# A change to a kernel

A Trainium2 kernel in raw Bass. Each change is traced through the code before it is run; then its result is given, and at the end why.

## The inputs

From the reference program:

~~~python
D_MODEL = 1024
BATCH = 1
SEQ = 256
DEPTH = 2
N_MEM = 256
HEAD_DIM = 64
N_MEM_HEADS = 4
MEM_WIDTH = N_MEM_HEADS * HEAD_DIM
CONV_WIDTH = D_MODEL - MEM_WIDTH
CONV_K = 3
N_Q_HEADS = CONV_WIDTH // HEAD_DIM
N_KV_HEADS = 4
GROUP = N_Q_HEADS // N_KV_HEADS
Q_WIDTH = N_Q_HEADS * HEAD_DIM
KV_WIDTH = N_KV_HEADS * HEAD_DIM
A_PROJ = 3 * CONV_WIDTH + MEM_WIDTH
B_PROJ = Q_WIDTH + MEM_WIDTH
WINDOW = 128
BLOCK = 128
REL_BUCKETS = 32
REL_MAX_DIST = 128
D_FF = ((8 * D_MODEL + 3 * 256 - 1) // (3 * 256)) * 256
N_A = DEPTH // 2
N_B = DEPTH - N_A
EPS = 1e-5
N_MIXERS = 2
N_ML_LAYERS = (DEPTH + 1) // 2
N_NSA_LAYERS = DEPTH // 2
RMS_EPS = 1e-6
LN_EPS = 1e-6
NEG_INF = -1e30
ML_INNER = 2 * D_MODEL
ML_HEADS = 4
ML_DH = ML_INNER // ML_HEADS
ML_CONV = 4
ML_QKV_BLK = 4
ML_NBLK = ML_INNER // ML_QKV_BLK
ML_CHUNK = 64
NSA_HEADS = 16
NSA_GROUPS = 4
NSA_HPG = NSA_HEADS // NSA_GROUPS
NSA_DK = 64
NSA_DV = 64
NSA_INNER = NSA_HEADS * NSA_DV
ROPE_DIM = NSA_DK // 4
def setup_inputs(seed=0):
    out = dict(first_inputs(seed))
    for name, value in second_inputs(seed + 1).items():
        if name != "x":
            out[name + "_2"] = value
    return out
def setup_inputs(seed=0):
    import zlib
    import numpy as np
    out = dict(_drawn_inputs(seed))
    spreads = {}
    factors = {'kv_norm': 3.934,
     'b_sinks': 6.75,
     'mem_norm': 7.967,
     'ml_conv_b_2': 3.077,
     'ml_ln_w_2': 5.395,
     'ml_skip_2': 8.0,
     'nsa_norm_2': 8.0,
     'nsa_b_gate_2': 8.0,
     'nsa_cmp_pe_2': 4.659,
     'final_norm_2': 2.957}
    for name, (base, spread) in spreads.items():
        noise = np.random.default_rng([zlib.crc32(name.encode()), seed]).standard_normal(out[name].shape)
        drawn = base * np.exp(spread * noise) if base else spread * noise
        out[name] = __import__('jax').numpy.asarray(drawn.astype(out[name].dtype))
    for name, factor in factors.items():
        out[name] = (out[name] * factor).astype(out[name].dtype)
    return out
~~~

## The kernel

This version passes the check below. Parts that the changes do not touch are left out, as marked.

~~~python
from contextlib import ExitStack
import numpy as np
import concourse.bass as bass
from concourse import mybir
F32 = mybir.dt.float32
F32R = mybir.dt.float32r
ALU = mybir.AluOpType
ACT = mybir.ActivationFunctionType
AX_X = mybir.AxisListType.X
P = 128
T = 256
D = 1024
KC = D // P
HD = 64
CONV_CH = 6
DFF = 2816
FC = DFF // P
# ... lines 18 to 21 left out
ML_HEADS = 4
ML_CH = 16
# ... lines 24 to 70 left out
FFN_ORDER = [("gu", 0, j) for j in range(4)] + [e for g in range(FG) for e in (
    [("gu", g + 1, j) for j in range(4)] if g + 1 < FG else []) + [("out", 2 * g), ("out", 2 * g + 1)]]
OUT_ORDER = [("out", k) for k in range(KC)]
# ... lines 74 to 82 left out
PB_OUT = _plan(OUT_ORDER, [])
PF1 = _plan(FFN_ORDER, [])
Z_EARLY = (ML_CH - 2, ML_CH - 1)
# ... lines 86 to 92 left out
PM = _plan([("x", c) for c in range(3)] + [("z", c) for c in Z_EARLY] + [("x", c) for c in range(3, ML_CH)]
# ... lines 94 to 108 left out
Y_B = Y_FFN0 + FG
Y_FFN1 = Y_B + 8
# ... lines 111 to 113 left out
S_FFN0, S_FFN1, S_ML = 0, FC, 2 * FC
# ... lines 115 to 118 left out
(Q_A, Q_FFN0, Q_KV, Q_FFN1, Q_FINAL1, Q_ML, Q_NSA, Q_FINAL2) = range(8)
ROW_A, ROW_KV, ROW_ML, ROW_NSA = range(4)
def swa_head(i):
    c, par = i // 2, i % 2
    return 3 * (2 * (c // 3) + par) + c % 3
# ... lines 124 to 130 stand in the diff
            return ctx.enter_context(nc.semaphore(name))
        base = (nc.sbuf_base + 63) // 64 * 64
        room = nc.sbuf_usable_end - base
# ... lines 134 to 139 left out
        def place(name, at, shape, dt=F32):
            return nc.alloc_sbuf_tensor_at(name, shape, dt, offset=base + at)
        def own(name, shape, dt=F32):
            n = int(np.prod(shape[1:])) * 4
            return place(name, region(n), shape, dt)
# ... lines 145 to 148 left out
        hxa_at = region(16384)
        hxa = place("hxa", hxa_at, [P, KC, 2, T], F32R)
        xsq_at = region(8192)
# ... lines 152 to 159 stand in the diff
        cols = own("cols", [P, NCOLS])
        ident = own("ident", [P, P])
        ones = own("ones", [P, P])
        causal = own("causal", [P, P])
        rope = own("rope", [P, 2, T])
        perm = own("perm", [P, P])
        sel4 = own("sel4", [4, 4, P])
        w2 = own("w2", [P, 2, HD])
# ... lines 168 to 176 left out
        nmax = own("nmax", [P, 2, 6])
        sums = own("sums", [P, 3, 6])
        coef = own("coef", [P, 3, 6])
# ... lines 180 to 186 stand in the diff
        B = region(16384)
        C = region(17792)
        Dr = region(16384)
        E = region(16384)
        F = region(12 * 384 * 4)
# ... lines 192 to 196 left out
        gatew = place("gatew", E + 13824, [P, KC, 48])
# ... lines 198 to 209 left out
        x0T = place("x0T", F, [P, KC, T])
        prob = place("prob", C, [P, 3, 800])
        pT = place("pT", C + 9600, [P, 2, 1024])
# ... lines 213 to 226 stand in the diff
        g_n = place("g_n", A + 2048, [4, T])
        g_e = place("g_e", A + 3072, [4, T])
        g_F = place("g_F", A + 4096, [4, T])
# ... lines 230 to 236 left out
        h_t = place("h_t", A + 8192 + 7168, [P, T])
        h_sq = place("h_sq", F, [P, 4, T])
        h_w = place("h_w", F + 4096, [P, 2, 512])
# ... lines 240 to 246 stand in the diff
        blk = place("blk", F, [P, 2, 16, 4, NCMP])
        zs = place("zs", F + 8192, [P, 8, T])
        nq = place("nq", Dr, [P, 8, T])
# ... lines 250 to 269 left out
        ps = ctx.enter_context(nc.psum_tensor("ps", [P, 8, 512], F32))
        def col(name, i=0, n=1, rows=slice(0, P)):
            if name == "final1*ml":
                return gain2[:, i:i + 1]
            a = COLS[name][0] + i
            return cols[rows, a:a + n]
# ... lines 276 to 284 stand in the diff
            sem(n) for n in ("consts_set", "gain2_ready", "gw_ready", "bias_ready"))
        x_ready, sq_ready, sq_added, sq_summed, sumsq_ready, std_ready, rms_ready, rrow_turned = (
            sem(n) for n in ("x_ready", "sq_ready", "sq_added", "sq_summed", "sumsq_ready", "std_ready",
                             "rms_ready", "rrow_turned"))
        x_turned, ssq_ready, std2_ready, rt2_ready, diag_ready, rrow_made, rrow_ready, x1_ready, out_ready = (
            sem(n) for n in ("x_turned", "ssq_ready", "std2_ready", "rt2_ready", "diag_ready", "rrow_made",
                             "rrow_ready", "x1_ready", "out_ready"))
        xg_ready, ms_ready = sem("xg_ready"), sem("ms_ready")
        hi_ready, lo_ready = sem("hi_ready"), sem("lo_ready")
        swamask_landed = sem("swamask_landed")
        silu_ready, prod_ready, yhi_ready, y_ready, acc_done = (
            sem(n) for n in ("silu_ready", "prod_ready", "yhi_ready", "y_ready", "acc_done"))
        gu_done, h_ready, h_turned = (sem(n) for n in ("gu_done", "h_ready", "h_turned"))
        scores_ready, rowmax_ready, exp_ready, coef_ready, probs_ready, probs2_ready = (
# ... lines 299 to 309 stand in the diff
        ml_scored, ml_rows_made, ml_rows_copied, ml_log_decayed, ml_decayed, ml_masked, ml_weighed, v_centred = (
            sem(n) for n in ("ml_scored", "ml_rows_made", "ml_rows_copied", "ml_log_decayed", "ml_decayed",
                             "ml_masked", "ml_weighed", "v_centred"))
        ml_summed, ml_den_ready, ml_squared, ml_sq_summed, ml_var_ready, ml_std_ready, ml_normed, ml_done = (
            sem(n) for n in ("ml_summed", "ml_den_ready", "ml_squared", "ml_sq_summed", "ml_var_ready",
                             "ml_std_ready", "ml_normed", "ml_done"))
        q_turned, rt_ready, q_cos, q_roped = (sem(n) for n in ("q_turned", "rt_ready", "q_cos", "q_roped"))
        n_scored, n_max, n_cmax, n_exp, n_cexp, n_coef, n_sel, n_win, n_cmp, n_turned, n_copied, n_out, n_zeroed = (
            sem(n) for n in ("n_scored", "n_max", "n_cmax", "n_exp", "n_cexp", "n_coef", "n_sel", "n_win", "n_cmp",
                             "n_turned", "n_copied", "n_out", "n_zeroed"))
        glog_done, glog_copied, glog_turned, glog_ready, gexp_ready = (
            sem(n) for n in ("glog_done", "glog_copied", "glog_turned", "glog_ready", "gexp_ready"))
        blk_ready, h1_sum, h1_ready, cmp_sum, cmp_ready = (
            sem(n) for n in ("blk_ready", "h1_sum", "h1_ready", "cmp_sum", "cmp_ready"))
        z_tanh, z_silu = (sem(n) for n in ("z_tanh", "z_silu"))
        dve_chain, act_chain, out_stored = sem("dve_chain"), sem("act_chain"), sem("out_stored")
        def z_of(c):
            if c < 2:
                return zpre[:, c, :]
            return zlo[:, c, :] if c < 8 else zhi[:, c - 8, :]
# ... lines 330 to 337 left out
        class Chain:
            def __init__(self, eng, s):
                self.eng, self.sem, self.n = eng, s, 0
            def __call__(self, ins):
                ins.then_inc(self.sem, 1)
                self.n += 1
                self.eng.wait_ge(self.sem, self.n)
        block = ctx.enter_context(nc.Block())
        @block.sync
        def _(sp):
            sp.dma_start(raw[:, 0, :], stream[0]).then_inc(landed[0], 16)
            sp.dma_start(cols[:], cols_d).then_inc(cols_landed, 16)
            for u in range(1, RAW):
                sp.dma_start(raw[:, u % RAW, :], stream[u]).then_inc(landed[u % RAW], 16)
            def load(u, s):
                sp.wait_ge(wl_ready, u - RAW + 1)
                sp.dma_start(raw[:, s % RAW, :], stream[u]).then_inc(landed[s % RAW], 16)
            load(RAW, RAW)
            sp.dma_start(ident[:], ident_d).then_inc(ident_landed, 16)
            sp.dma_start(x[:], x_d).then_inc(x_landed, 16)
            load(RAW + 1, RAW + 1)
            sp.dma_start(mem[:], memT).then_inc(mem_landed, 16)
# ... lines 360 to 371 left out
        def _(pe):
# ... lines 373 to 378 left out
            def project_to(u, s, bank, free, hx, first=None):
                if free is not None:
                    pe.wait_ge(proj_taken, free)
# ... lines 382 to 390 left out
            def project_tokens(c, hx):
                if c.free:
                    pe.wait_ge(proj_taken, c.free)
# ... lines 394 to 532 left out
            def ffn(plan, f, rnd, y0, hs):
# ... lines 534 to 561 left out
                def group(g, i=None):
# ... lines 563 to 570 left out
                    pe.wait_ge(y_ready, at(y0 + g + 1, 2))
# ... lines 572 to 586 left out
            for j, e in enumerate(A_PRE):
# ... lines 588 to 597 left out
                if e[0] == "V":
                    pe.wait_ge(ident_landed, 16)
# ... lines 600 to 602 left out
            pe.wait_ge(consts_landed, 16 * 6)
# ... lines 604 to 609 left out
            project(PB["q", 0], hxa, 32)
            project(PB["q", 1], hxa)
# ... lines 612 to 641 stand in the diff
                elif c < ML_CH + 2:
                    project(PM["z", c - ML_CH], hxa)
                if c == 2:
# ... lines 645 to 667 stand in the diff
                if h >= 1:
# ... lines 669 to 674 stand in the diff
            pe.matmul(ps[0:36, 3, 0:T], gsel[:], gq[:], start=True, stop=True).then_inc(gsum_ready, 1)
            ml_scores(1)
            project(PM["z", 2], hxa)
            pe.wait_ge(g_ready, 1)
            for st in range(2):
# ... lines 680 to 686 stand in the diff
                pe.wait_ge(ml_weighed, h + 1)
                pe.wait_ge(v_centred, h + 1)
# ... lines 689 to 717 left out
            for h in range(ML_HEADS):
# ... lines 719 to 725 left out
                if h == ML_HEADS - 1:
                    pe.wait_ge(proj_taken, PM["z", Z_LATE - 1].n + 1)
# ... lines 728 to 730 left out
            def rope_turn(r, bank, at):
                e = (("ks", 0), ("ks", 1), ("kw", 0), ("kw", 1))[r] if r < 4 else ("q", r - 4)
                pe.wait_ge(proj_taken, PN[e].n + 1)
                if 2 <= r < 6:
                    pe.wait_ge(q_roped, r - 1)
                src = (ks[:, 0, :], ks[:, 1, :], kw[:, 0, :], kw[:, 1, :])[r] if r < 4 else nq[:, r - 4, :]
                pe.matmul(ps[:, bank, at:at + T], perm[:], src, start=True, stop=True).then_inc(q_turned, 1)
# ... lines 738 to 762 left out
            for j, e in enumerate(N_PRE):
# ... lines 764 to 769 left out
                if j == 2:
                    pe.wait_ge(w1_landed, 16)
# ... lines 772 to 889 left out
        def _(act):
            link = Chain(act, act_chain)
# ... lines 892 to 924 left out
            def highs(hx, gain, turned, banks, lows=None):
                for b in range(4):
# ... lines 927 to 929 left out
                    for k in (2 * b, 2 * b + 1):
                        act.activation(hx[:, k, 0, :], ps[:, banks[b], k % 2 * T:k % 2 * T + T], ACT.Copy,
                                       scale=col(gain, k)).then_inc(hi_ready, 1)
# ... lines 933 to 951 left out
            def exps(t):
# ... lines 953 to 958 left out
                def one(dst, src, j):
                    return act.activation(prob[:, t % 3, dst], src, ACT.Exp, bias=nmax[:, b, j:j + 1],
                                          accum_out=sums[:, t % 3, j:j + 1])
# ... lines 962 to 985 left out
            def ffn(plan, f, q, s0, y0, rnd, gain):
                u0 = plan["gu", 0, 0]
                def ahead_at(u, i):
                    v = u + AHEAD
                    if i is None:
                        split(v)
                        return
                    act.wait_ge(unit_done, 12 * i + (v - RING + 1))
                    act.wait_ge(landed[v % RAW], 64 * i + 16 * (v // RAW + 1))
                    act.activation(wh[:, v % RING, :], raw[:, v % RAW, :], ACT.Copy).then_inc(wh_ready, 1)
                def group(g, i=None):
                    def at(n, per):
                        return n if i is None else per * i + n
                    bank = 4 + 2 * (g % 2)
                    a = u0 + 3 + 6 * g
                    for t in range(2):
                        if t == 0:
                            act.wait_ge(gu_done, at(FG * f + g + 1, 2))
                        else:
                            act.wait_ge(unit_done, at((u0 + 6 * g + 2) if g else u0 + 4, 12))
                        act.activation(f_s[:, t, :], ps[:, bank + t, 0:T], ACT.Silu, scale=rt2[:, q, t:t + 1])\
                            .then_inc(silu_ready, 1)
                    ahead_at(a, i)
                    if g + 1 < FG:
                        ahead_at(a + 1, i)
                        ahead_at(a + 2, i)
                    act.wait_ge(h_turned, at(FG * f + g + 1, 2))
                    act.activation(y[:, 2 * (g % 2):2 * (g % 2) + 2, 0, :],
                                   ps[:, bank, :].rearrange("p (c t) -> p c t", c=2), ACT.Copy).then_inc(yhi_ready, 1)
                    for n in range(3, 6) if g + 1 < FG else ():
                        ahead_at(a + n, i)
                square_sum(q, 0, rnd)
                highs(hxa, gain, rnd, TURNED)
                ahead(u0)
                square_sum(q, 1, rnd)
                root2(q, 0)
                ahead(u0 + 1)
                ahead(u0 + 2)
                act.wait_ge(rt2_ready, q + 1)
                group(0)
                with act.Fori(0, (FG - 3) // 2) as i:
                    group(1, i)
                    group(2, i)
                group(FG - 2)
                group(FG - 1)
                ahead(u0 + 6 * FG - 2)
            for p in range(4):
                act.dma_start(x0T[:, 2 * p:2 * p + 2, :], xT[:, 2 * p:2 * p + 2, :]).then_inc(xT_landed[p], 16)
            split(0)
            act.wait_ge(cols_landed, 16)
# ... lines 1036 to 1045 left out
            for j, e in enumerate(A_PRE):
                if j == 1:
                    act.wait_ge(mem_landed, 16)
# ... lines 1049 to 1077 left out
            for c in range(ML_CH + 3):
                if c < ML_CH:
# ... lines 1080 to 1094 left out
                    elif c >= 3:
                        ahead(PM["x", c].u)
                elif c < ML_CH + 2:
                    ahead(PM["z", c - ML_CH].u)
# ... lines 1099 to 1111 stand in the diff
                    act.activation(xconv[:, c, :], cacc[:], ACT.Silu, bias=col("mlconvb", c)).then_inc(xconv_ready, 1)
# ... lines 1113 to 1120 stand in the diff
            act.wait_ge(g_m, 1)
            act.activation(g_em[:], g_n[:], ACT.Exp, scale=-1.0).then_inc(g_em_ready, 1)
            ahead(PM["z", 2].u)
            ahead(PM["z", 3].u)
            def decays(h):
                act.wait_ge(ml_log_decayed, h + 1)
                act.activation(h_em[:, h % 2, :], ps[:, 2, T:2 * T], ACT.Copy).then_inc(ml_rows_copied, 1)
# ... lines 1128 to 1131 left out
            def gate_silu(c):
                act.wait_ge(proj_taken, PM["z", Z_LATE - 1].n + 1)
                if c >= 2:
                    act.wait_ge(prod_ready, M_ML + c - 1)
                act.activation(z_s[:, c % 2, :], z_of(c), ACT.Silu).then_inc(silu_ready, 1)
# ... lines 1137 to 1165 left out
            for j, e in enumerate(N_PRE):
                ahead_of(PN[e], e)
                if j == 9:
# ... lines 1169 to 1171 left out
                    act.activation(glog[:], ps[0:48, 4, T:2 * T], ACT.Copy).then_inc(glog_copied, 1)
                if j == 11:
# ... lines 1174 to 1176 left out
                    act.activation(gates[:], gates[:], ACT.Exp, scale=-1.0).then_inc(gexp_ready, 1)
            def n_exps(t):
# ... lines 1179 to 1181 left out
                for st in range(2):
                    o = slice(st * P, st * P + P + st * P)
                    for b in range(2):
                        e = act.activation(nprob[:, t % 3, 384 * b + o.start:384 * b + o.stop],
                                           ps[:, 2 * (t % 2) + b, o], ACT.Exp,
                                           bias=nmax[:, t % 2, 2 * b + st:2 * b + st + 1],
                                           accum_out=sums[:, t % 3, 2 * b + st:2 * b + st + 1])
# ... lines 1189 to 1242 left out
        def _(dve):
            link = Chain(dve, dve_chain)
# ... lines 1245 to 1280 left out
            def take_from(u, bank, dst, r, scale=None):
                dve.wait_ge(unit_done, u + 1)
                src = ps[:, bank, 0:T]
# ... lines 1284 to 1294 left out
            def take_tokens(c, dst, r):
# ... lines 1296 to 1299 left out
                mm.then_inc(proj_taken, 1)
# ... lines 1301 to 1303 left out
            def residual(rnd, u_last):
                for p in range(4):
                    o = slice(p % 2 * 512, p % 2 * 512 + 512)
                    if p < 3:
                        dve.wait_ge(acc_done, 3 * rnd + p + 1)
                    else:
                        dve.wait_ge(unit_done, u_last + 1)
                    dve.tensor_tensor(x[:, p // 2, o], x[:, p // 2, o], ps[:, p, :], ALU.add).then_inc(x_ready, 1)
# ... lines 1312 to 1381 left out
                    mm.then_inc(probs_ready, 1)
            def head_low(t):
# ... lines 1384 to 1390 stand in the diff
                    low(v, v + 1 if i is None else 12 * i + (v + 1))
                def group(g, i=None):
                    def at(n, per):
                        return n if i is None else per * i + n
                    bank = 4 + 2 * (g % 2)
                    a = u0 + 3 + 6 * g
                    for t in range(2):
                        dve.wait_ge(silu_ready, at(s0 + 2 * g + t + 1, 4))
                        dve.scalar_tensor_tensor(out=f_h[:, t, :], in0=ps[:, bank + t, T:2 * T],
                                                 scalar=rt2[:, q, t:t + 1], in1=f_s[:, t, :], op0=ALU.mult,
                                                 op1=ALU.mult).then_inc(h_ready, 1)
                    ahead_at(a, i)
                    if g + 1 < FG:
                        ahead_at(a + 1, i)
                        ahead_at(a + 2, i)
                    dve.wait_ge(yhi_ready, at(y0 + g + 1, 2))
                    sl = slice(2 * (g % 2), 2 * (g % 2) + 2)
                    dve.tensor_tensor(y[:, sl, 1, :], ps[:, bank, :].rearrange("p (c t) -> p c t", c=2),
                                      y[:, sl, 0, :].bitcast(F32), ALU.subtract).then_inc(y_ready, 1)
                    for n in range(3, 6) if g + 1 < FG else ():
                        ahead_at(a + n, i)
                residual(rnd, u_last)
                lows_turned(hxa, gain, stage, TURNED)
                ahead(u_last)
                ahead(u0)
                invert2(q)
# ... lines 1417 to 1427 stand in the diff
            dve.memset(ones[:], 1.0).then_inc(consts_set, 1)
            dve.memset(eps[:, 0:1], EPS1)
# ... lines 1430 to 1432 left out
            dve.wait_ge(cols_landed, 16)
            low(0, 1)
            lows(x0T, hxa, "mix0", 0)
            dve.tensor_tensor(gain2[:], col("final1", 0, KC), col("ml", 0, KC), ALU.mult).then_inc(gain2_ready, 1)
            for u in range(1, 4):
                low(u, u + 1)
            def take_a(e):
# ... lines 1440 to 1451 left out
                dve.wait_ge(proj_taken, c.n + 1)
# ... lines 1453 to 1460 left out
            for j, e in enumerate(A_PRE):
# ... lines 1462 to 1464 left out
                if j == 0:
                    dve.wait_ge(ident_landed, 16)
# ... lines 1467 to 1479 left out
            def gate_weights():
                dve.wait_ge(consts_landed, 16 * 6)
                link(dve.tensor_copy(gwh[:], gatew[:]))
                dve.tensor_tensor(gwl[:], gatew[:], gwh[:].bitcast(F32), ALU.subtract).then_inc(gw_ready, 1)
# ... lines 1484 to 1499 left out
            for c in range(2):
                ahead(PB["q", c].u)
                take(PB["q", c], qm[:, c, :], R, scale=SCALE)
# ... lines 1503 to 1509 stand in the diff
            ahead(PF1["out", FC - 1])
            def norm_x(r, rows, done):
                for p in range(4):
                    xh = x[:, p // 2, p % 2 * 512:p % 2 * 512 + 512]
                    dve.scalar_tensor_tensor(out=xh, in0=xh, scalar=r[:, p // 2:p // 2 + 1],
# ... lines 1515 to 1531 stand in the diff
                        dve.scalar_tensor_tensor(out=ms[:], in0=rt2[:, Q_FINAL1, :], scalar=1.0 / D,
                                                 in1=rt2[:, Q_FINAL1, :], op0=ALU.mult, op1=ALU.mult)\
# ... lines 1534 to 1541 left out
                        for k in range(3):
                            take_from(PM["x", k].u, PM["x", k].bank, xpad[:, k, 3:T + 3], Rm)
                        for z in Z_EARLY:
# ... lines 1545 to 1551 stand in the diff
                        dve.wait_ge(xconv_ready, c)
                    link(dve.tensor_scalar(cacc[:], xp[:, 0:T], col("mlconv", c), None, ALU.mult))
                    for tap in (1, 2, 3):
                        e = dve.scalar_tensor_tensor(out=cacc[:], in0=xp[:, tap:tap + T],
                                                     scalar=col("mlconv", ML_CH * tap + c), in1=cacc[:],
                                                     op0=ALU.mult, op1=ALU.add)
                        if tap < 3:
                            link(e)
# ... lines 1560 to 1573 stand in the diff
                    take(PM["z", c - ML_CH - 1], z_of(c - ML_CH - 1), Rm)
            dve.wait_ge(gsum_ready, 1)
            dve.tensor_scalar(g_i[:], ps[0:4, 3, 0:T], col("bif", rows=slice(0, 4)), None, ALU.add)
# ... lines 1577 to 1584 stand in the diff
            link(dve.tensor_tensor(g_n[:], g_n[:], g_e[:], ALU.subtract))
            link(dve.tensor_tensor_scan(g_F[:], g_f[:], g_n[:], 0.0, ALU.mult, ALU.add))
# ... lines 1587 to 1609 left out
            def gated(a, b):
                for c in range(a, b):
                    if c < ML_CH:
                        dve.wait_ge(silu_ready, S_ML + c + 1)
                        if c >= 2:
# ... lines 1615 to 1621 stand in the diff
                        low_part(z_y[:, (c - 1) % 2, :], (c - 1) % 4, Y_ML + c - 1)
                        if c < ML_CH:
# ... lines 1624 to 1627 left out
            for h in range(ML_HEADS):
# ... lines 1629 to 1663 left out
                e.then_inc(ml_normed, 1)
                if h == ML_HEADS - 1:
# ... lines 1666 to 1672 stand in the diff
            residual(4, PM_OUT["out", ML_CH - 1])
            lows_turned(hxa, "nsa", 7, TURNED)
            ahead(PM_OUT["out", ML_CH - 1])
            def rotate(r, bank, at):
                src = (ks[:, 0, :], ks[:, 1, :], kw[:, 0, :], kw[:, 1, :])[r] if r < 4 else nq[:, r - 4, :]
# ... lines 1678 to 1681 left out
                dve.tensor_tensor(dst, dst, rt[:], ALU.add).then_inc(q_roped, 1)
# ... lines 1683 to 1726 left out
            def n_rope(c):
                dve.wait_ge(q_turned, 5 + c)
                dve.wait_ge(q_roped, 4 + c)
                dve.tensor_tensor(rt[:], ps[:, 7, T:2 * T], rope[:, 1, :], ALU.mult).then_inc(rt_ready, 1)
            def n_maxima(t):
# ... lines 1732 to 1734 left out
                dve.tensor_tensor(diag, diag, causal[:].unsqueeze(1).unsqueeze(1).to_broadcast([P, 2, 2, P]), ALU.add)                    .then_inc(dve_chain, 1)
# ... lines 1736 to 1742 left out
                dve.tensor_reduce(nm[:, :, 1], both[:, :, P:384], AX_X, ALU.max, negate=True).then_inc(n_max, 1)
# ... lines 1744 to 1831 left out
        def _(pool):
# ... lines 1833 to 1842 left out
            for dst, src in ((causal[:], causal_d), (rope[:], rope_d), (perm[:], perm_d), (sel4[:], sel_d),
                             (w2[:], w2_d), (gatew[:], gatew_d)):
                pool.dma_start(dst, src).then_inc(consts_landed, 16)
            pool.wait_ge(lo_ready, 8)
            pool.dma_start(swamask[:], swamask_d).then_inc(swamask_landed, 16)
            pool.wait_ge(swamask_landed, 16)
            for h in range(12):
                pool.wait_ge(unit_done, PF0["gu", 0, 0] + 8 + 4 * h)
                pool.dma_start(biasm[:, h, :], bias_d[:, h, :]).then_inc(bias_landed, 16)
                pool.wait_ge(bias_landed, 16 * (h + 1))
# ... lines 1853 to 1861 stand in the diff
                pool.wait_ge(ssq_ready, 2 * Q_FINAL1 + p // 2 + 1)
# ... lines 1863 to 1869 stand in the diff
                pool.wait_ge(xg_ready, 2 * t + 2)
                nc.gpsimd.tensor_scalar(x[:, t, :], x[:, t, :], rt2[:, Q_FINAL1, t:t + 1], None, ALU.mult)\
                    .then_inc(x1_ready, 2)
# ... lines 1873 to 1879 stand in the diff
                d = h_w[:, h % 2, :].rearrange("p (i c) -> p i c", c=T)[:, :, 0:P]
                nc.gpsimd.affine_select(out=d, in_=d, compare_op=ALU.is_ge, fill=0.0, base=0,
# ... lines 1882 to 1885 left out
            pool.dma_start(w1[:], w1_d).then_inc(w1_landed, 16)
            pool.wait_ge(x_ready, 20)
# ... lines 1888 to 1900 left out
            for j in range(4):
                pool.wait_ge(proj_taken, PN[N_PRE[j]].n + 1)
# ... lines 1903 to 1907 left out
            for c in range(1, N_PAIRS):
                pool.wait_ge(proj_taken, PN["q", c].n + 1)
                nc.gpsimd.tensor_tensor(nqr[:, c, :], nq[:, c, :], rope[:, 0, :], ALU.mult).then_inc(q_cos, 1)
                pool.wait_ge(q_cos, c)
                pool.wait_ge(rt_ready, c)
                nc.gpsimd.tensor_tensor(nqr[:, c, :], nqr[:, c, :], rt[:], ALU.add).then_inc(q_roped, 1)
def stream_units(a):
    units = []
    def chunk(w, lo_or_cols):
        cols = np.arange(lo_or_cols, lo_or_cols + P) if np.isscalar(lo_or_cols) else lo_or_cols
        units.append(w[:, cols].reshape(KC, P, P).transpose(1, 0, 2).reshape(P, 1024))
# ... lines 1919 to 1923 left out
    def ffn(i):
        g, u, d = a["w_gate"][i], a["w_up"][i], a["w_down"][i]
        def group(n):
            c = slice(2 * P * n, 2 * P * n + 2 * P)
            gu = np.concatenate([g[:, c], u[:, c]], 1)
            units.extend(gu.reshape(4, 2, P, 512).transpose(0, 2, 1, 3).reshape(4, P, 1024))
        group(0)
        for n in range(FG):
            if n + 1 < FG:
                group(n + 1)
            rows(d, slice(2 * P * n, 2 * P * n + P))
            rows(d, slice(2 * P * n + P, 2 * P * n + 2 * P))
# ... lines 1936 to 1978 left out
def lay_out(a):
# ... lines 1980 to 1984 left out
    def col(v):
        return np.asarray(v).reshape(-1, P).T
# ... lines 1987 to 2022 left out
    rope = np.zeros((P, 2, T), f)
    rope[:, 0] = 1
    perm = np.zeros((P, P), f)
    for b in (0, HD):
        for e in range(8):
            rope[b + e, 0] = rope[b + 8 + e, 0] = np.cos(ang[:, e])
            rope[b + e, 1] = -np.sin(ang[:, e])
            rope[b + 8 + e, 1] = np.sin(ang[:, e])
            perm[b + 8 + e, b + e] = perm[b + e, b + 8 + e] = 1
# ... lines 2032 to 2047 stand in the diff
    w1 = np.asarray(a["nsa_cmp_w1_2"])[0].reshape(2, 16, P, P).transpose(2, 0, 1, 3)
    w2 = np.asarray(a["nsa_cmp_w2_2"])[0].transpose(1, 0, 2)
    return {
        "xT": np.asarray(a["x"])[0].reshape(T, KC, P).transpose(2, 1, 0),
        "x": np.asarray(a["x"])[0].reshape(2, P, D).transpose(1, 0, 2),
# ... lines 2053 to 2059 stand in the diff
    from concourse import bacc
    from concourse.bass_utils import run_bass_kernel_spmd
    arrays = lay_out({k: np.asarray(v) for k, v in inputs.items()})
# ... lines 2063 to 2071 left out
~~~

## The check

Each version is built for the chip and then run in the instruction-level simulator with its race detector on. The run must end, and the outputs must be finite and agree with the reference within bounds. A version can fail by a data race, a semaphore race, a deadlock, NaN or inf, wrong values, a read of memory that it has not written, or a refusal by the build. The simulator fills memory that was never written with NaN and refuses most reads of bytes that still belong to an earlier tile.

## Change 1, to the kernel above

~~~diff
--- before.py
+++ after.py
@@ -124,7 +124,7 @@
 def nsa_head(i):
     c, par = i // 2, i % 2
     return 4 * (2 * (c // 4) + par) + c % 4
-def build(nc, xT, x_d, memT, stream, cols_d, ident_d, causal_d, bias_d, swamask_d, rope_d, perm_d, sel_d, bd_d, wif_d,
+def build(nc, xT, x_d, memT, stream, cols_d, ident_d, causal_d, bias_d, swamask_d, rope_d, perm_d, sel_d, bd_d, mlw_d,
           gsel_d, gatew_d, w1_d, w2_d, rows_d, out):
     with ExitStack() as ctx:
         def sem(name):
@@ -152,8 +152,7 @@
         xsq = place("xsq", xsq_at, [P, KC, T])
         xjunk = place("xjunk", xsq_at, [P, D])
         grow2 = place("grow2", xsq_at + 4096, [P, D])
-        wif = place("wif", xsq_at, [P, 48, 32])
-        gsel = place("gsel", xsq_at + 6144, [96, 36])
+        gw8 = place("gw8", xsq_at + 4096, [P, 2, ML_CH, 32])
         R = own("R", [P, T])
         Rm = own("Rm", [P, T])
         std = own("std", [P, T])
@@ -180,7 +179,7 @@
         esink = own("esink", [P, 3, 2])
         gates = own("gates", [P, 2, 48])
         gcol = own("gcol", [P, 2, 4])
-        vbar = own("vbar", [P, 2])
+        vmean = own("vmean", [P, 2])
         gwh = own("gwh", [P, KC, 48], F32R)
         gwl = own("gwl", [P, KC, 48], F32R)
         A = region(16384)
@@ -213,14 +212,22 @@
         biasm = place("biasm", F, [P, 12, 384])
         swamask = place("swamask", Dr + 4096, [P, 384])
         grow1 = place("grow1", C + 12288, [P, D])
-        bdqk = place("bdqk", A, [P, 2, ML_CH, P])
+        mlw_at = C
+        bdc = place("bdc", mlw_at, [P, 3, ML_CH, 4])
+        wkr = place("wkr", mlw_at + 768, [P, ML_CH, 4, 4])
+        wifr = place("wifr", mlw_at + 1792, [P, 3 * ML_CH, 8, 4])
+        blkmask = place("blkmask", mlw_at + 7936, [P, 32, 4])
+        mlw = place("mlw", mlw_at, [P, 2112])
+        m4 = place("m4", mlw_at + 8448, [P, ML_CH, 4])
+        g8 = place("g8", mlw_at + 8704, [P, 3 * ML_CH, 8])
+        mbd = place("mbd", A + 8192, [P, ML_CH, P])
         bdv = place("bdv", F, [P, ML_CH, P])
-        xpad = place("xpad", F + 8192, [P, 3, T + 3])
+        xpad = place("xpad", F + 8192, [P, 4, T + 3])
+        gsel = place("gsel", F + 12352, [64, 36])
         cacc = place("cacc", C + 16384, [P, T])
-        vTc = place("vTc", F + 11328, [P, 2, T])
         xconv = place("xconv", B, [P, ML_CH, T])
         mq = place("mq", C, [P, ML_CH, T])
-        mkk = place("mkk", Dr, [P, ML_CH, T])
+        skipx = place("skipx", Dr, [P, ML_CH, T])
         mvt = place("mvt", E, [P, 2, ML_CH * P])
         g_f = place("g_f", A, [4, T])
         g_i = place("g_i", A + 1024, [4, T])
@@ -240,7 +247,7 @@
         zlo = place("zlo", xsq_at, [P, 8, T])
         zhi = place("zhi", F + 8192, [P, 8, T])
         zpre = place("zpre", F + 16384, [P, 2, T])
-        gq = place("gq", A + 8192 + 3072, [96, T])
+        gq = place("gq", A, [64, T])
         z_s = place("z_s", hxa_at, [P, 2, T])
         z_y = place("z_y", hxa_at + 2048, [P, 2, T])
         w1 = place("w1", B, [P, 2, 16, P])
@@ -276,9 +283,9 @@
         landed = [sem(f"landed{i}") for i in range(RAW)]
         xT_landed = [sem(f"xT_landed{i}") for i in range(4)]
         x_landed, grow1_landed, grow2_landed = sem("x_landed"), sem("grow1_landed"), sem("grow2_landed")
-        mem_landed, cols_landed, ident_landed, consts_landed, bias_landed, bd_landed, wif_landed, w1_landed = (
+        mem_landed, cols_landed, ident_landed, consts_landed, bias_landed, bd_landed, mlw_landed, w1_landed = (
             sem(n) for n in ("mem_landed", "cols_landed", "ident_landed", "consts_landed", "bias_landed", "bd_landed",
-                             "wif_landed", "w1_landed"))
+                             "mlw_landed", "w1_landed"))
         wh_ready, wl_ready, unit_done, proj_taken = (
             sem(n) for n in ("wh_ready", "wl_ready", "unit_done", "proj_taken"))
         consts_set, gain2_ready, gw_ready, bias_ready = (
@@ -299,11 +306,11 @@
             sem(n) for n in ("scores_ready", "rowmax_ready", "exp_ready", "coef_ready", "probs_ready",
                              "probs2_ready"))
         turned, pT_copied, pT2_copied, head_out = (sem(n) for n in ("turned", "pT_copied", "pT2_copied", "head_out"))
-        conv_ready, xconv_ready, qk_ready, qk_copied, vT_ready, vT_copied, vt_ready, vt_copied, skip_ready = (
-            sem(n) for n in ("conv_ready", "xconv_ready", "qk_ready", "qk_copied", "vT_ready", "vT_copied",
-                             "vt_ready", "vt_copied", "skip_ready"))
+        conv_ready, xconv_ready, qk_ready, qk_copied, v_done, vmean_ready, skip_ready, mbd_ready, gw8_ready, gw8_zeroed = (
+            sem(n) for n in ("conv_ready", "xconv_ready", "qk_ready", "qk_copied", "v_done", "vmean_ready",
+                             "skip_ready", "mbd_ready", "gw8_ready", "gw8_zeroed"))
         gsel_landed = sem("gsel_landed")
-        gparts_ready, gq_copied = sem("gparts_ready"), sem("gq_copied")
+        gq_copied = sem("gq_copied")
         gsum_ready, g_negabs, g_ln, g_ready, g_m, g_em_ready, g_turned, gcol_ready = (
             sem(n) for n in ("gsum_ready", "g_negabs", "g_ln", "g_ready", "g_m", "g_em_ready", "g_turned",
                              "gcol_ready"))
@@ -612,30 +619,20 @@
             attend(SWA[0], MEM_B[1], PB, B_FILL, hxa, PB_OUT, Y_B, range(KC))
             ffn(PF1, 1, 2, Y_FFN1, 5)
             turn_x(3, TURNED)
-            def qkv(c):
+            def chunk(c):
                 pe.wait_ge(xconv_ready, c + 1)
                 if c >= 2:
                     pe.wait_ge(qk_copied, c - 1)
-                pe.matmul(ps[:, c % 2, 0:T], bdqk[:, 0, c, :], xconv[:, c, :], start=True, stop=True)
-                pe.matmul(ps[:, c % 2, T:2 * T], bdqk[:, 1, c, :], xconv[:, c, :], start=True, stop=True)\
-                    .then_inc(qk_ready, 1)
-                if c >= 1:
-                    pe.wait_ge(vT_copied, c)
-                pe.matmul(ps[:, 2, 0:T], bdv[:, c, :], xpad[:, c % 3, 3:T + 3], start=True, stop=True)\
-                    .then_inc(vT_ready, 1)
-            def gate_sums(c):
-                pe.wait_ge(qk_copied, c + 1)
-                pe.wait_ge(vT_copied, c + 1)
-                for j, src in enumerate((mq[:, c, :], mkk[:, c, :], vTc[:, c % 2, :])):
-                    mm = pe.matmul(ps[32 * j:32 * j + 32, 3, 0:T], wif[:, ML_CH * j + c, :], src, start=(c == 0),
+                pe.matmul(ps[:, c % 2, 0:T], mbd[:, c, :], xconv[:, c, :], start=True, stop=True).then_inc(qk_ready, 1)
+                if c % 4 == 0 and c:
+                    pe.wait_ge(v_centred, c // 4)
+                for st in range(2):
+                    pe.matmul(ps[:, (2, 7)[st], c % 4 * P:c % 4 * P + P],
+                              xpad[:, c % 4, 3 + st * P:3 + st * P + P], bdv[:, c, :], start=True, stop=True)
+                for j, src in enumerate((xconv[:, c, :], xpad[:, c % 4, 3:T + 3])):
+                    mm = pe.matmul(ps[32 * j:32 * j + 32, 3, 0:T], gw8[:, j, c, :], src, start=(c == 0),
                                    stop=(c == ML_CH - 1))
-                if c == ML_CH - 1:
-                    mm.then_inc(gparts_ready, 1)
-                if c >= 1:
-                    pe.wait_ge(vt_copied, c)
-                for st in range(2):
-                    mm = pe.transpose(ps[:, 7, st * P:st * P + P], vTc[:, c % 2, st * P:st * P + P], ident[:])
-                mm.then_inc(vt_ready, 1)
+                mm.then_inc(v_done, 1)
             for c in range(ML_CH + 3):
                 if c < ML_CH:
                     project(PM["x", c], hxa, 48 if c == 0 else None)
@@ -645,23 +642,21 @@
                     project(PM["z", Z_EARLY[0]], hxa)
                     rrow(ROW_ML, 0)
                     project(PM["z", Z_EARLY[1]], hxa)
-                    pe.wait_ge(bd_landed, 32)
+                    pe.wait_ge(bd_landed, 16)
+                    pe.wait_ge(mbd_ready, 1)
+                    pe.wait_ge(gw8_ready, 1)
+                    pe.wait_ge(proj_taken, PM["z", Z_EARLY[1]].n + 1)
                 if c >= 3:
-                    qkv(c - 3)
-                if c == 3:
-                    pe.wait_ge(wif_landed, 16)
-                    pe.wait_ge(proj_taken, PM["z", Z_EARLY[1]].n + 1)
-                if c >= 4:
-                    gate_sums(c - 4)
-            gate_sums(ML_CH - 1)
+                    chunk(c - 3)
             def ml_scores(h):
+                pe.wait_ge(qk_copied, 4 * h + 4)
                 if h >= 2:
                     pe.wait_ge(ml_weighed, h - 1)
                 for c in range(4):
-                    pe.matmul(ps[:, h % 2, 0:T], mkk[:, 4 * h + c, 0:P], mq[:, 4 * h + c, :], start=(c == 0),
+                    pe.matmul(ps[:, h % 2, 0:T], xconv[:, 4 * h + c, 0:P], mq[:, 4 * h + c, :], start=(c == 0),
                               stop=(c == 3))
                 for c in range(4):
-                    mm = pe.matmul(ps[:, h % 2, T:T + P], mkk[:, 4 * h + c, P:T], mq[:, 4 * h + c, P:T],
+                    mm = pe.matmul(ps[:, h % 2, T:T + P], xconv[:, 4 * h + c, P:T], mq[:, 4 * h + c, P:T],
                                    start=(c == 0), stop=(c == 3))
                 mm.then_inc(ml_scored, 1)
             def ml_rows(h):
@@ -669,6 +664,7 @@
                     pe.wait_ge(ml_rows_copied, h)
                 pe.matmul(ps[:, 2, 0:T], sel4[:, h, :], g_M[:], start=True, stop=True)
                 pe.matmul(ps[:, 2, T:2 * T], sel4[:, h, :], g_em[:], start=True, stop=True).then_inc(ml_rows_made, 1)
+            pe.wait_ge(qk_copied, ML_CH)
             ml_scores(0)
             pe.wait_ge(gq_copied, 1)
             pe.wait_ge(gsel_landed, 16)
@@ -680,7 +676,7 @@
                 mm = pe.transpose(ps[:, 3, T + 4 * st:T + 4 * st + 4], g_g[0:4, st * P:st * P + P], ident[0:4, 0:4])
             mm.then_inc(g_turned, 1)
             project(PM["z", 3], hxa)
-            pe.wait_ge(vt_copied, ML_CH)
+            pe.wait_ge(v_centred, ML_HEADS)
             pe.wait_ge(g_em_ready, 1)
             pe.wait_ge(gcol_ready, 1)
             def ml_values(h):
@@ -1099,13 +1095,14 @@
                 if c >= 3:
                     b = c - 3
                     act.wait_ge(qk_ready, b + 1)
-                    act.activation(mq[:, b, :], ps[:, b % 2, 0:T], ACT.Copy)
-                    act.activation(mkk[:, b, :], ps[:, b % 2, T:2 * T], ACT.Copy).then_inc(qk_copied, 1)
-                    act.wait_ge(vT_ready, b + 1)
-                    if b >= 2:
-                        act.wait_ge(vt_ready, b - 1)
-                    act.activation(vTc[:, b % 2, :], ps[:, 2, 0:T], ACT.Copy).then_inc(vT_copied, 1)
-                    act.activation(xconv[:, b, :], xconv[:, b, :], ACT.Copy, scale=col("skip", b))\
+                    act.activation(mq[:, b, :], ps[:, b % 2, 0:T], ACT.Copy).then_inc(qk_copied, 1)
+                    if b % 4 == 3:
+                        act.wait_ge(v_done, b + 1)
+                        for st in range(2):
+                            act.activation(mvt[:, st, 512 * (b // 4):512 * (b // 4) + 512], ps[:, (2, 7)[st], :],
+                                           ACT.Copy, scale=-1.0 / 512, accum_out=vmean[:, st:st + 1])\
+                                .then_inc(vmean_ready, 1)
+                    act.activation(skipx[:, b, :], xconv[:, b, :], ACT.Copy, scale=col("skip", b))\
                         .then_inc(skip_ready, 1)
                 if c < ML_CH:
                     act.wait_ge(conv_ready, c + 1)
@@ -1113,8 +1110,8 @@
             for c in range(2):
                 act.wait_ge(proj_taken, PM["z", c].n + 1)
                 act.activation(z_of(c), z_of(c), ACT.Silu).then_inc(silu_ready, 1)
-            act.wait_ge(gparts_ready, 1)
-            act.activation(gq[:], ps[0:96, 3, 0:T], ACT.Copy).then_inc(gq_copied, 1)
+            act.wait_ge(v_done, ML_CH)
+            act.activation(gq[:], ps[0:64, 3, 0:T], ACT.Copy).then_inc(gq_copied, 1)
             act.wait_ge(g_negabs, 1)
             link(act.activation(g_e[:], g_n[:], ACT.Exp))
             act.activation(g_e[:], g_e[:], ACT.Ln, bias=eps[0:4, 2:3]).then_inc(g_ln, 1)
@@ -1384,7 +1381,7 @@
                 kind, layer, i = TASKS[t]
                 c = i // 2 + (6 if kind == "mem" else 0)
                 low_part(ps[:, 6, 0:T], c, Y_OF_PAIR[t // 2])
-            def ffn(plan, f, q, s0, y0, rnd, u_last, gain, stage, between=None):
+            def ffn(plan, f, q, s0, y0, rnd, u_last, gain, stage, between, later=None):
                 u0 = plan["gu", 0, 0]
                 def ahead_at(u, i):
                     v = u + AHEAD
@@ -1417,11 +1414,12 @@
                 ahead(u0 + 1)
                 ahead(u0 + 2)
                 group(0)
-                if between is not None:
-                    between()
+                between()
                 with dve.Fori(0, (FG - 3) // 2) as i:
                     group(1, i)
                     group(2, i)
+                if later is not None:
+                    later()
                 group(FG - 2)
                 group(FG - 1)
                 ahead(u0 + 6 * FG - 2)
@@ -1503,7 +1501,21 @@
             def take_b(e):
                 take(PB[e], qm[:, e[1], :], R, scale=SCALE)
             attend(SWA[0], MEM_B[1], PB, B_FILL, take_b, PB_OUT)
-            ffn(PF1, 1, Q_FFN1, S_FFN1, Y_FFN1, 2, PB_OUT["out", 7], "ffn1", 5)
+            def score_weights():
+                dve.wait_ge(mlw_landed, 16)
+                link(dve.tensor_tensor(wkr[:], wkr[:], bdc[:, 0].unsqueeze(2).to_broadcast([P, ML_CH, 4, 4]), ALU.mult))
+                link(dve.tensor_reduce(m4[:], wkr[:], AX_X, ALU.add))
+                dve.tensor_tensor(mbd[:].rearrange("p c (b s) -> p c b s", s=4),
+                                  blkmask[:].unsqueeze(1).to_broadcast([P, ML_CH, 32, 4]),
+                                  m4[:].unsqueeze(2).to_broadcast([P, ML_CH, 32, 4]), ALU.mult).then_inc(mbd_ready, 1)
+            def gate_sum_weights():
+                link(dve.tensor_tensor(wifr[:], wifr[:], bdc[:].rearrange("p m c r -> p (m c) r").unsqueeze(2)
+                                       .to_broadcast([P, 3 * ML_CH, 8, 4]), ALU.mult))
+                link(dve.tensor_reduce(g8[:], wifr[:], AX_X, ALU.add))
+                dve.wait_ge(gw8_zeroed, 1)
+                dve.tensor_tensor(gw8[:, 0, :, 0:8], g8[:, 0:ML_CH, :], g8[:, ML_CH:2 * ML_CH, :], ALU.add)
+                dve.tensor_copy(gw8[:, 1, :, 0:8], g8[:, 2 * ML_CH:3 * ML_CH, :]).then_inc(gw8_ready, 1)
+            ffn(PF1, 1, Q_FFN1, S_FFN1, Y_FFN1, 2, PB_OUT["out", 7], "ffn1", 5, score_weights, gate_sum_weights)
             dve.wait_ge(gain2_ready, 1)
             residual(3, PF1["out", FC - 1])
             lows_turned(hxa, "final1*ml", 6, TURNED)
@@ -1515,17 +1527,16 @@
                                              in1=rows[:, p % 2 * 512:p % 2 * 512 + 512], op0=ALU.mult,
                                              op1=ALU.mult).then_inc(done, 1)
             def centre(h):
-                v = mvt[:, :, 512 * h:512 * h + 512]
-                link(dve.tensor_reduce(vbar[:], v, AX_X, ALU.add))
-                link(dve.tensor_scalar(vbar[:], vbar[:], -1.0 / 512, None, ALU.mult))
                 for st in range(2):
-                    e = dve.tensor_scalar(v[:, st, :], v[:, st, :], vbar[:, st:st + 1], None, ALU.add)
+                    dve.wait_ge(vmean_ready, 2 * h + st + 1)
+                    v = mvt[:, st, 512 * h:512 * h + 512]
+                    e = dve.tensor_scalar(v, ps[:, (2, 7)[st], :], vmean[:, st:st + 1], None, ALU.add)
                 e.then_inc(v_centred, 1)
-            for b in range(3):
+            for b in range(4):
                 dve.memset(xpad[:, b, 0:3], 0.0)
             for c in range(ML_CH + 4):
                 if c < ML_CH:
-                    xp = xpad[:, c % 3, :]
+                    xp = xpad[:, c % 4, :]
                     ch = PM["x", c]
                     if c == 0:
                         invert2(Q_FINAL1)
@@ -1545,7 +1556,8 @@
                             take(PM["z", z], z_of(z), Rm)
                     elif c >= 3:
                         ahead(ch.u)
-                        dve.wait_ge(vT_ready, c - 2)
+                        if c >= 4:
+                            dve.wait_ge(v_done, c - 3)
                         take_from(ch.u, ch.bank, xp[:, 3:T + 3], Rm)
                     dve.wait_ge(proj_taken, ch.n + 1)
                     if c >= 1:
@@ -1560,14 +1572,8 @@
                     e.then_inc(conv_ready, 1)
                     if c < 2:
                         ahead(PM["z", Z_EARLY[c]].u)
-                if c >= 4:
-                    b = c - 4
-                    dve.wait_ge(vt_ready, b + 1)
-                    dve.tensor_copy(mvt[:, :, b * P:(b + 1) * P],
-                                    ps[:, 7, 0:T].rearrange("p (s v) -> p s v", s=2)).then_inc(vt_copied, 1)
-                    if b % 4 == 3 and b < ML_CH - 1:
-                        dve.wait_ge(vt_copied, b + 1)
-                        centre(b // 4)
+                if c >= 3 and (c - 3) % 4 == 3:
+                    centre((c - 3) // 4)
                 if ML_CH <= c < ML_CH + 2:
                     ahead(PM["z", c - ML_CH].u)
                 if ML_CH < c <= ML_CH + 2:
@@ -1577,8 +1583,6 @@
             link(dve.tensor_scalar(g_f[:], ps[32:36, 3, 0:T], col("bif", rows=slice(32, 36)), None, ALU.add))
             link(dve.tensor_scalar(g_n[:], g_f[:], -1.0, None, ALU.mult))
             dve.tensor_tensor(g_n[:], g_n[:], g_f[:], ALU.min).then_inc(g_negabs, 1)
-            dve.wait_ge(vt_copied, ML_CH)
-            centre(ML_HEADS - 1)
             dve.wait_ge(g_ln, 1)
             link(dve.tensor_scalar(g_n[:], g_f[:], 0.0, None, ALU.min))
             link(dve.memset(g_f[:], 1.0))
@@ -1615,7 +1619,7 @@
                             dve.wait_ge(y_ready, Y_ML + c - 1)
                         if c % 4 == 0:
                             dve.wait_ge(ml_done, c // 4 + 1)
-                        dve.tensor_tensor(z_y[:, c % 2, :], z_of(c) if c < 2 else z_s[:, c % 2, :], xconv[:, c, :],
+                        dve.tensor_tensor(z_y[:, c % 2, :], z_of(c) if c < 2 else z_s[:, c % 2, :], skipx[:, c, :],
                                           ALU.mult)\
                             .then_inc(prod_ready, 1)
                     if c >= 1:
@@ -1666,7 +1670,7 @@
                     gated(9, 10)
                     dve.wait_ge(ml_normed, h + 1)
                     dve.wait_ge(skip_ready, ML_CH)
-                    xc = xconv[:, 4 * h:4 * h + 4, :]
+                    xc = skipx[:, 4 * h:4 * h + 4, :]
                     dve.tensor_tensor(xc, xc, h_sq[:], ALU.add).then_inc(ml_done, 1)
             gated(10, ML_CH + 1)
             dve.wait_ge(x1_ready, 4)
@@ -1853,9 +1857,9 @@
                 nc.gpsimd.tensor_tensor(biasm[:, h, :], biasm[:, h, :], swamask[:], ALU.add).then_inc(bias_ready, 1)
             pool.wait_ge(x_ready, 12)
             pool.dma_start(grow1[:], rows_d[0]).then_inc(grow1_landed, 16)
-            pool.wait_ge(x_ready, 16)
-            pool.dma_start(bdqk[:], bd_d[:, 0:2]).then_inc(bd_landed, 16)
-            pool.dma_start(bdv[:], bd_d[:, 2]).then_inc(bd_landed, 16)
+            pool.dma_start(mlw[:], mlw_d).then_inc(mlw_landed, 16)
+            pool.dma_start(bdv[:], bd_d).then_inc(bd_landed, 16)
+            nc.gpsimd.memset(gw8[:], 0.0).then_inc(gw8_zeroed, 1)
             pool.wait_ge(grow1_landed, 16)
             pool.wait_ge(x_turned, 16)
             for p in range(4):
@@ -1863,7 +1867,6 @@
                 xh = x[:, p // 2, p % 2 * 512:p % 2 * 512 + 512]
                 nc.gpsimd.tensor_tensor(xh, xh, grow1[:, p % 2 * 512:p % 2 * 512 + 512], ALU.mult).then_inc(xg_ready, 1)
             pool.wait_ge(ssq_ready, 2 * Q_ML + 2)
-            pool.dma_start(wif[:], wif_d).then_inc(wif_landed, 16)
             pool.dma_start(gsel[:], gsel_d).then_inc(gsel_landed, 16)
             pool.wait_ge(rt2_ready, Q_FINAL1 + 1)
             for t in range(2):
@@ -1873,7 +1876,7 @@
             def skip(h):
                 pool.wait_ge(skip_ready, ML_CH)
                 pool.wait_ge(ml_normed, h + 1)
-                xc = xconv[:, 4 * h:4 * h + 4, :]
+                xc = skipx[:, 4 * h:4 * h + 4, :]
                 nc.gpsimd.tensor_tensor(xc, xc, h_sq[:], ALU.add).then_inc(ml_done, 1)
             for h in range(ML_HEADS):
                 pool.wait_ge(ml_decayed, h + 1)
@@ -2032,16 +2035,19 @@
     sel = np.zeros((4, 4, P), f)
     for h in range(4):
         sel[h, h] = 1
-    bd = np.zeros((P, 3, ML_CH, P), f)
-    for m, name in enumerate(("ml_w_q_2", "ml_w_k_2", "ml_w_v_2")):
-        w = np.asarray(a[name])[0].reshape(ML_CH, 32, 4, 4)
-        for b in range(32):
-            bd[4 * b:4 * b + 4, m, :, 4 * b:4 * b + 4] = w[:, b].transpose(2, 0, 1)
-    wif = np.zeros((P, 48, 32), f)
-    w = np.asarray(a["ml_w_if_2"])[0].reshape(48, P, 8).transpose(1, 0, 2)
-    wif[:, :, 0:8] = w
-    gsel = np.zeros((96, 36), f)
-    for part in range(3):
+    bd = np.zeros((P, ML_CH, P), f)
+    w = np.asarray(a["ml_w_v_2"])[0].reshape(ML_CH, 32, 4, 4)
+    for b in range(32):
+        bd[4 * b:4 * b + 4, :, 4 * b:4 * b + 4] = w[:, b].transpose(2, 0, 1)
+    qkv = np.stack([np.asarray(a[n])[0].reshape(ML_CH, 32, 4, 4) for n in ("ml_w_q_2", "ml_w_k_2", "ml_w_v_2")])
+    bdc = qkv.transpose(2, 4, 0, 1, 3).reshape(P, 3 * ML_CH * 4)
+    wkr = np.repeat(qkv[1].transpose(1, 0, 3, 2).reshape(32, 1, -1), 4, 1).reshape(P, -1)
+    w = np.asarray(a["ml_w_if_2"])[0].reshape(3, ML_CH, 32, 4, 8)
+    wifr = np.repeat(w.transpose(2, 0, 1, 4, 3).reshape(32, 1, -1), 4, 1).reshape(P, -1)
+    own = np.repeat(np.repeat(np.eye(32, dtype=f), 4, 0), 4, 1)
+    mlw = np.concatenate([bdc, wkr, wifr, own], 1)
+    gsel = np.zeros((64, 36), f)
+    for part in range(2):
         for m in range(4):
             gsel[32 * part + m, m] = gsel[32 * part + 4 + m, 32 + m] = 1
     gatew = np.asarray(a["nsa_w_in_2"])[0][:, 3584:3632].reshape(KC, P, 48).transpose(1, 0, 2)
@@ -2053,7 +2059,7 @@
         "memT": np.asarray(a["mem"])[0].reshape(T, KC, P).transpose(2, 1, 0),
         "stream": stream_units(a), "cols": cols, "ident": np.eye(P, dtype=f),
         "causal": np.where(j <= q, 0, NEG).astype(f), "bias": bias, "swamask": np.where(ok, 0, NEG).astype(f),
-        "rope": rope, "perm": perm, "sel": sel, "bd": bd, "wif": wif, "gsel": gsel, "gatew": gatew, "w1": w1, "w2": w2,
+        "rope": rope, "perm": perm, "sel": sel, "bd": bd, "mlw": mlw, "gsel": gsel, "gatew": gatew, "w1": w1, "w2": w2,
         "rows": np.stack([np.broadcast_to(np.asarray(a[n]), (P, D)) for n in ("final_norm", "final_norm_2")]),
     }
 def kernel(**inputs):
~~~

### Trace

1. Hunks in order.
   - `build` takes `mlw_d`. `gw8` replaces `wif`/`gsel` in xsq, `vbar` becomes `vmean`, and `mlw` with its views plus `m4`/`g8` sit in C.
   - `mbd` is at A+8192, `xpad` gets four slots, `gsel` moves to F+12352, `skipx` takes Dr, and `gq` moves to A.
   - Semaphores: `v_done`, `vmean_ready`, `mbd_ready`, `gw8_ready`, `gw8_zeroed`, `mlw_landed` come in. Six go out: `vT_ready`, `vT_copied`, `vt_ready`, `vt_copied`, `gparts_ready`, `wif_landed`.
   - PE: `chunk` replaces `qkv`/`gate_sums` (banks 0, 1, 2, 7, 3), and scores read `xconv` as keys.
   - ACT: copies `mq`, accumulates `vmean`, writes `skipx`, then `gq`.
   - DVE: `between` becomes mandatory, `later` is added, along with two weight builders, a new `centre` and new `xpad` waits.
   - Pool: earlier DMAs, a memset of `gw8`, and `skip` on `skipx`.
   - Host: new `bd`, `mlw`, `gsel`.

2. Bytes. `bdc` is 192 floats = 768 B; `wkr` 256 floats, ending at 1792; `wifr` 1536 floats, ending at 7936; `blkmask` 128 floats, ending at 8448 = 2112*4. `m4` ends at 8704 and `g8` at 10240, below `grow1` at 12288. `xpad` is 4*259*4 = 4144 B, ending at F+12336; `gsel` occupies 12352..12496. `Z_EARLY` 14 and 15 are `zhi` slots 6 and 7, from F+14336. `gw8` is 2*16*32*4 = 4096 B, ending at xsq+8192. `xjunk` covers only the first 4096. Nothing printed and live at once overlaps.

3. Are the regions free when filled? Pool waits `x_ready` 12, which is the end of `residual(2)`, after attention B. Hence `prob`, `pT` and `biasm` are dead. F is also filled with `biasm` during FFN0, under `unit_done` waits, so the printed code treats F as free in an FFN. `grow1` was already loaded at this point into C. `mbd` is written at A+8192 inside FFN1, whereas the old load into A waited for `x_ready` 16. The placements of `f_s`, `f_h` and `y` are left out, so this overlap cannot be decided from the printed lines; no printed FFN operand is shown there.

4. Is `mbd` the right product? Host `bdc[4b+i, m, c, o]` holds W_m[o,i], and `wkr[4b+*, c, s, r]` holds Wk[r,s]. The reduce over r gives m4[p,c,s] = sum Wq[r,p]*Wk[r,s]. The mask spreads s into block b only. The matmul gives mq[s,t] = sum_p mbd[p,s]*xconv[p,t] = (Wk^T Wq x)[s]. Its product with raw `xconv` equals the old k.q. The algebra closes.

5. Gates. `wifr` is (b, m, c, gate, o) and the reduce gives W_m^T times the gate weight. q and k parts are added in slot 0 for `xconv`; v is slot 1 for raw `xpad`. `gsel` with two parts of 32 rows sums partitions m and 32+m, and 4+m with 36+m. `gq` has 64 rows, matching `ps[0:64, 3]`. Columns 8..31 of `gw8` are memset by Pool before DVE passes `gw8_zeroed`; PE passes `gw8_ready`, raised by the later of two DVE writes in a strict FIFO. No unwritten read.

6. DVE operands: `wkr`, `wifr` and `mbd` patterns have at most three free dimensions, with zero-step broadcasts, all in SBUF and from partition 0. RAW pairs are held by `link`. `later()` follows the Fori; do Python chain counts stay true? The printed group body raises `h_ready` and `y_ready`, not `dve_chain`. `low` is left out, but later `link` calls already depended on the same count after this loop.

7. Is `between()` called with None? The FFN1 call passes `score_weights`. The FFN0 call is in left-out lines; a `gate_weights` function stands just before them. Its argument is not visible and no fault is assumed.

8. V path, first trips. Chunk 0 writes banks 2 and 7 columns 0..127, chunk 3 columns 384..511. Each is a complete matmul with `start=True`. As the Trainium skill's page on PSUM says, start clears bits and not data, so earlier columns survive. ACT at c=6 (b=3) waits `v_done` 4, writes -v/512 to `mvt` and accumulates -mean into `vmean`. DVE `centre(0)` waits `vmean_ready` 1 then 2, and writes ps + vmean. While DVE reads bank 2, ACT may read bank 7: different banks. Chunk 4 waits `v_centred` 1 before rewriting either bank, and `vmean` cannot be overwritten sooner than `v_done` 8.

9. Bank 3 accumulates rows 0:32 and 32:64 over 16 chunks. Their starts at c=0 fall in different quadrants, so neither clears the other. ACT reads after `v_done` 16; the `gsum` matmul waits `gq_copied`. Closed.

10. `xpad` reuse. DVE at c=4 waits `v_done` 1, chunk 0, the last reader of slot 0; `v_done` rides on the chunk's last matmul, and matmuls complete in order. At c=15 it waits 12, chunk 11, slot 3. At c=3 slot 3 is fresh, its first three columns zeroed by the `range(4)` memset.

11. Cycles? PE iteration 6 runs chunk 3, needing `xconv_ready` 4 from ACT iteration 3 and `qk_copied` 2. ACT iteration 6 waits `v_done` 4, DVE iteration 6 centres after its convolution, PE iteration 7 then runs chunk 4. DVE at c=7 waits `v_done` 4, already met. Last: `centre(3)` at DVE c=18 needs chunk 15 in PE iteration 18, which needs `v_centred` 3 only at chunk 12. ACT's c=18 is its last trip. The chain advances.

12. `mq` in C overwrites `bdc`, `m4`, `g8`. ACT's first write follows `qk_ready` 1, issued after PE passed `gw8_ready`, after all DVE reads. Later chunks reaching `grow1` lie behind `x1`-path work as earlier. `gq` in A shares bytes with `g_f`; DVE writes `g_f` after `gsum_ready`, raised by the reader of `gq`. `xconv` stays raw for the scores, and `skipx` is read by Pool and DVE behind `skip_ready` 16 and `ml_done`. `nq` reuses Dr only in the next stage, past `residual(4)`.

13. Bank 2 and `ml_rows`: g_M comes from DVE work after `centre(3)` in its queue, so the last reader of bank 2 is done before rows land there. `bd_landed` 16 matches its single DMA, and `gsel_landed` is still awaited.

14. Weighing: arithmetic, counts and reuse close. The riskiest new access is `mbd` written into A during FFN1, with some placements unseen; for the `xpad`/bank 2/7 recycling, `pe.wait_ge(v_centred, c // 4)` and `dve.wait_ge(v_done, c - 3)` close it. The forecast is a pass.

Verdict before the run: it passes the check (chance of passing: 80 in 100).

### Result

The version read memory that it had not written, or went out of bounds.

~~~text
RuntimeError: Attempt to read data for sbuf tensor wkr_112 (id: 69) accessed memory that's potentially conflicting with
  - mlw_115 (line 141, 
~~~

## Trying a fix

The message refuses a read through `wkr_112` (id 69) because its bytes conflict with `mlw_115`; line 141, in `mlw`'s entry, is the allocation inside `place`. The rest is cut. The change lays `mlw` over `bdc`, `wkr`, `wifr` and `blkmask`: 192+256+1536+128 = 2112 floats. The only load writes `mlw[:]`, so the bytes belong to `mlw` when `score_weights` first reads `wkr[:]`. Step 2 counts these as views, but each `place` makes a separate tensor. A repair must have the reader's own tensor written. Four DMAs, at columns 0, 192, 448 and 1984, do that and keep every arithmetic line; they mend `bdc`, `wifr` and `blkmask` too. `mlw` goes, and the wait becomes 64. `m4` and `g8` lie past `mlw` and are written under their own names.

~~~diff
--- before.py
+++ after.py
@@ -218,5 +218,4 @@
         wifr = place("wifr", mlw_at + 1792, [P, 3 * ML_CH, 8, 4])
         blkmask = place("blkmask", mlw_at + 7936, [P, 32, 4])
-        mlw = place("mlw", mlw_at, [P, 2112])
         m4 = place("m4", mlw_at + 8448, [P, ML_CH, 4])
         g8 = place("g8", mlw_at + 8704, [P, 3 * ML_CH, 8])
@@ -1503,5 +1502,5 @@
             attend(SWA[0], MEM_B[1], PB, B_FILL, take_b, PB_OUT)
             def score_weights():
-                dve.wait_ge(mlw_landed, 16)
+                dve.wait_ge(mlw_landed, 16 * 4)
                 link(dve.tensor_tensor(wkr[:], wkr[:], bdc[:, 0].unsqueeze(2).to_broadcast([P, ML_CH, 4, 4]), ALU.mult))
                 link(dve.tensor_reduce(m4[:], wkr[:], AX_X, ALU.add))
@@ -1858,5 +1857,9 @@
             pool.wait_ge(x_ready, 12)
             pool.dma_start(grow1[:], rows_d[0]).then_inc(grow1_landed, 16)
-            pool.dma_start(mlw[:], mlw_d).then_inc(mlw_landed, 16)
+            for dst, o, n in ((bdc[:].rearrange("p m c r -> p (m c r)"), 0, 192),
+                              (wkr[:].rearrange("p c s r -> p (c s r)"), 192, 256),
+                              (wifr[:].rearrange("p m o r -> p (m o r)"), 448, 1536),
+                              (blkmask[:].rearrange("p b s -> p (b s)"), 1984, 128)):
+                pool.dma_start(dst, mlw_d[:, o:o + n]).then_inc(mlw_landed, 16)
             pool.dma_start(bdv[:], bd_d).then_inc(bd_landed, 16)
             nc.gpsimd.memset(gw8[:], 0.0).then_inc(gw8_zeroed, 1)
~~~

Each tensor is now filled under its own name, and the 64 is reached only when all four loads have landed, before the first read. The offsets match the host's concatenation and end at 2112. The new risk is small: four flat, contiguous rows on one semaphore. The larger doubt is a fault so far hidden, chiefly `mbd` in A during FFN1, where placements are left out, and the recycled banks 2 and 7. A pass is more likely than not. Chance of passing: 70 in 100.

The patched version passed the check.

The pass confirms that filling each part under its own name quiets the check; the patched version was not run on a chip. Bytes, values and the order of load before read stay the same. It gives up the single load: four DMAs, awaited as 64. Having the reader's own tensor written can also be met from the reader's side, by reading slices of `mlw`. "Step 2 counts these as views": step 1 does.

## Why change 1 failed

The deciding rule comes from the check's statement and the message: most reads under one tensor of bytes last written under another are refused. Before the change, `bdqk`, `bdv` and `wif` were each loaded and read under one name. Only the checker objects to this read: the code orders it after the full increments of the load, which by the Trainium skill's page on DMA means the data has landed.

The trace in hindsight. Step 2 did the byte sums for `bdc`, `wkr`, `wifr` and `blkmask` inside `mlw` and concluded "Nothing printed and live at once overlaps". Those four overlap `mlw` entirely, by design, and are live together with it. Step 4 then used `wkr` and `bdc` without asking under which name their bytes were written. The `place` helper, which calls `nc.alloc_sbuf_tensor_at` each time, together with the lone `pool.dma_start(mlw[:], mlw_d)` and the stated refusal to read another tile's bytes, showed the failure before the run.

Step 6 passed the operands on shape, partition and memory alone. Step 5's "No unwritten read" was argued for `gw8` only, and the inputs `wifr` and `bdc` escaped it. Step 14 then said that reuse closes and named `mbd` in A as the riskiest new access; the riskiest was the read of `wkr`.

Step 3's open question about `mbd` in A during FFN1 is no fault in the simulator: the patched version keeps that placement and passes.

To carry over. When a DMA or an engine's write fills a buffer whose parts are placed as separate tensors at the same addresses, check that each part is read through the tensor that was written; a matching offset and a completion wait do not satisfy this checker.
